# A change to a kernel

A Trainium2 kernel in raw Bass for eight cores. Each change is traced through the code before it is run; then its result is given, and at the end why.

## The reference

~~~python
import functools
import jax, jax.numpy as jnp
from jax import lax
import numpy as np
D_MODEL = 2048
BATCH = 4
SEQ = 2048
DEPTH = 1
DEC_BATCH = 128
DEC_SEQ = 8
PAST_LEN = 16384
PAGE_SIZE = 128
ATTN_WIDTH = D_MODEL // 2
CONV_CH = D_MODEL - ATTN_WIDTH
HEAD_DIM = 64
N_HEADS = ATTN_WIDTH // HEAD_DIM
N_KV_HEADS = max(1, N_HEADS // 4)
GROUP = N_HEADS // N_KV_HEADS
KV_WIDTH = N_KV_HEADS * HEAD_DIM
WINDOW = 128
BLOCK = 128
CONV_K = 3
D_FF = ((8 * D_MODEL // 3 + 255) // 256) * 256
IN_WIDTH = ATTN_WIDTH + 2 * KV_WIDTH + 3 * CONV_CH
SPLITS = [ATTN_WIDTH, ATTN_WIDTH + KV_WIDTH, ATTN_WIDTH + 2 * KV_WIDTH,
          ATTN_WIDTH + 2 * KV_WIDTH + CONV_CH, ATTN_WIDTH + 2 * KV_WIDTH + 2 * CONV_CH]
EPS = 1e-6
NEG = -1e30
kernel_name = "hymba_swa_sink_shortconv_convffn_step"
def _rmsnorm(x, g):
    xf = x.astype(jnp.float32)
    y = xf * lax.rsqrt(jnp.mean(xf * xf, axis=-1, keepdims=True) + EPS) * g.astype(jnp.float32)
    return y.astype(x.dtype)
def _alibi_slopes():
    h = jnp.arange(1, N_HEADS + 1, dtype=jnp.float32)
    return jnp.exp2(-8.0 * h / N_HEADS).reshape(N_KV_HEADS, GROUP)
def _sink_attend(q, k, v, dist, valid, sinks):
    s = jnp.einsum('...qkgd,...skd->...kgqs', q, k,
                   preferred_element_type=jnp.float32) * (HEAD_DIM ** -0.5)
    slopes = _alibi_slopes()[:, :, None, None]
    s = jnp.where(valid, s - slopes * dist, NEG)
    sink = sinks.astype(jnp.float32).reshape(N_KV_HEADS, GROUP)[:, :, None]
    m = jnp.maximum(jnp.max(s, axis=-1), sink)
    p = jnp.exp(s - m[..., None])
    denom = jnp.sum(p, axis=-1) + jnp.exp(sink - m)
    w = (p / denom[..., None]).astype(v.dtype)
    return jnp.einsum('...kgqs,...skd->...qkgd', w, v)
def _attend_prompt(q, k, v, sinks):
    b, t = q.shape[:2]
    nb = t // BLOCK
    qb = q.reshape(b, nb, BLOCK, N_KV_HEADS, GROUP, HEAD_DIM)
    def with_prev(a):
        a = a.reshape(b, nb, BLOCK, N_KV_HEADS, HEAD_DIM)
        prev = jnp.concatenate([jnp.zeros_like(a[:, :1]), a[:, :-1]], axis=1)
        return jnp.concatenate([prev, a], axis=2)
    qi = jnp.arange(BLOCK)[:, None]
    kj = jnp.arange(2 * BLOCK)[None, :]
    dist = qi - kj + BLOCK
    key_pos = jnp.arange(nb)[:, None, None] * BLOCK + kj[None] - BLOCK
    valid = (dist >= 0) & (dist <= WINDOW) & (key_pos >= 0)
    out = _sink_attend(qb, with_prev(k), with_prev(v), dist.astype(jnp.float32),
                       valid[:, None, None], sinks)
    return out.reshape(b, t, ATTN_WIDTH)
def _attend_sample(q, k, v, sinks, k_buf, v_buf):
    b, t = q.shape[:2]
    kk = jnp.concatenate([k_buf.astype(k.dtype), k], axis=1)
    vv = jnp.concatenate([v_buf.astype(v.dtype), v], axis=1)
    qi = jnp.arange(t)[:, None]
    kj = jnp.arange(WINDOW + t)[None, :]
    dist = qi + WINDOW - kj
    valid = (dist >= 0) & (dist <= WINDOW)
    out = _sink_attend(q.reshape(b, t, N_KV_HEADS, GROUP, HEAD_DIM), kk, vv,
                       dist.astype(jnp.float32), valid, sinks)
    return out.reshape(b, t, ATTN_WIDTH)
def _causal_dwconv(u, prev, w):
    t = u.shape[1]
    ext = jnp.concatenate([prev.astype(u.dtype), u], axis=1)
    out = w[0] * ext[:, 0:t]
    for j in range(1, CONV_K):
        out = out + w[j] * ext[:, j:j + t]
    return out, ext[:, t:]
def _layer(x, attend_fn, conv_prev, ffn_prev, g_attn_norm, w_in, attn_sinks, conv_w,
           g_out_attn, g_out_conv, w_out, g_ffn_norm, w_gate, w_up, ffn_conv_w, ffn_conv_b, w_down):
    b, t, _ = x.shape
    h = _rmsnorm(x, g_attn_norm)
    q, k, v, gate_b, gate_c, u_in = jnp.split(h @ w_in, SPLITS, axis=-1)
    k = k.reshape(b, t, N_KV_HEADS, HEAD_DIM)
    v = v.reshape(b, t, N_KV_HEADS, HEAD_DIM)
    attn = attend_fn(q, k, v, attn_sinks)
    conv_out, conv_state = _causal_dwconv(gate_c * u_in, conv_prev, conv_w)
    sconv = gate_b * conv_out
    mixed = jnp.concatenate([_rmsnorm(attn, g_out_attn), _rmsnorm(sconv, g_out_conv)], axis=-1)
    x = x + mixed @ w_out
    h = _rmsnorm(x, g_ffn_norm)
    a, ffn_state = _causal_dwconv(h @ w_gate, ffn_prev, ffn_conv_w)
    x = x + (jax.nn.silu(a + ffn_conv_b) * (h @ w_up)) @ w_down
    return x, k, v, conv_state, ffn_state
def setup_inputs(seed: int = 0) -> dict:
    key = jax.random.key(seed)
    ks = jax.random.split(key, 24)
    f32 = jnp.float32
    nrm = lambda k, shape, s=1.0: (jax.random.normal(k, shape, f32) * s).astype(f32)
    gain = lambda k, shape: 1.0 + 0.02 * jax.random.normal(k, shape, f32)
    return {
        "x_prompt": nrm(ks[0], (BATCH, SEQ, D_MODEL)),
        "x_sample": nrm(ks[1], (DEC_BATCH, DEC_SEQ, D_MODEL)),
        "cache_k_window": nrm(ks[2], (DEPTH, DEC_BATCH, WINDOW, N_KV_HEADS, HEAD_DIM)),
        "cache_v_window": nrm(ks[3], (DEPTH, DEC_BATCH, WINDOW, N_KV_HEADS, HEAD_DIM)),
        "state_conv": nrm(ks[4], (DEPTH, DEC_BATCH, CONV_K - 1, CONV_CH)),
        "state_ffn_conv": nrm(ks[5], (DEPTH, DEC_BATCH, CONV_K - 1, D_FF)),
        "g_attn_norm": gain(ks[6], (DEPTH, D_MODEL)),
        "w_in": nrm(ks[7], (DEPTH, D_MODEL, IN_WIDTH), D_MODEL ** -0.5),
        "attn_sinks": nrm(ks[8], (DEPTH, N_HEADS), 0.5),
        "conv_w": nrm(ks[9], (DEPTH, CONV_K, CONV_CH), CONV_K ** -0.5),
        "g_out_attn": gain(ks[10], (DEPTH, ATTN_WIDTH)),
        "g_out_conv": gain(ks[11], (DEPTH, CONV_CH)),
        "w_out": nrm(ks[12], (DEPTH, D_MODEL, D_MODEL), D_MODEL ** -0.5),
        "g_ffn_norm": gain(ks[13], (DEPTH, D_MODEL)),
        "w_gate": nrm(ks[14], (DEPTH, D_MODEL, D_FF), D_MODEL ** -0.5),
        "w_up": nrm(ks[15], (DEPTH, D_MODEL, D_FF), D_MODEL ** -0.5),
        "ffn_conv_w": nrm(ks[16], (DEPTH, CONV_K, D_FF), CONV_K ** -0.5),
        "ffn_conv_b": nrm(ks[17], (DEPTH, D_FF), 0.01),
        "w_down": nrm(ks[18], (DEPTH, D_FF, D_MODEL), D_FF ** -0.5),
        "g_final": gain(ks[19], (D_MODEL,)),
    }
def reference(x_prompt, x_sample, cache_k_window, cache_v_window, state_conv, state_ffn_conv,
              g_attn_norm, w_in, attn_sinks, conv_w, g_out_attn, g_out_conv, w_out,
              g_ffn_norm, w_gate, w_up, ffn_conv_w, ffn_conv_b, w_down, g_final):
    yp, ys = x_prompt, x_sample
    bp = x_prompt.shape[0]
    kwp, vwp, cvp, ffp = [], [], [], []
    kws, vws, cvs, ffs = [], [], [], []
    for l in range(DEPTH):
        w = (g_attn_norm[l], w_in[l], attn_sinks[l], conv_w[l], g_out_attn[l], g_out_conv[l],
             w_out[l], g_ffn_norm[l], w_gate[l], w_up[l], ffn_conv_w[l], ffn_conv_b[l], w_down[l])
        conv0 = jnp.zeros((bp, CONV_K - 1, CONV_CH), yp.dtype)
        ffn0 = jnp.zeros((bp, CONV_K - 1, D_FF), yp.dtype)
        yp, kp, vp, cp, fp = _layer(yp, _attend_prompt, conv0, ffn0, *w)
        kwp.append(kp[:, -WINDOW:])
        vwp.append(vp[:, -WINDOW:])
        cvp.append(cp)
        ffp.append(fp)
        att_s = functools.partial(_attend_sample, k_buf=cache_k_window[l], v_buf=cache_v_window[l])
        ys, k_s, v_s, c_s, f_s = _layer(ys, att_s, state_conv[l], state_ffn_conv[l], *w)
        kws.append(jnp.concatenate([cache_k_window[l].astype(k_s.dtype), k_s], axis=1)[:, -WINDOW:])
        vws.append(jnp.concatenate([cache_v_window[l].astype(v_s.dtype), v_s], axis=1)[:, -WINDOW:])
        cvs.append(c_s)
        ffs.append(f_s)
    y_prompt = _rmsnorm(yp, g_final)
    y_sample = _rmsnorm(ys, g_final)
    return (y_prompt, y_sample,
            jnp.stack(kwp), jnp.stack(vwp), jnp.stack(cvp), jnp.stack(ffp),
            jnp.stack(kws), jnp.stack(vws), jnp.stack(cvs), jnp.stack(ffs))
~~~

## The kernel

This version passes the check below. Parts that the changes do not touch are left out, as marked.

~~~python
import numpy as np
from contextlib import ExitStack
import concourse.bass as bass
import concourse.mybir as mybir
from concourse.bass_utils import run_bass_kernel_spmd
F32 = mybir.dt.float32
BF16 = mybir.dt.bfloat16
F16 = mybir.dt.float16
ALU = mybir.AluOpType
AF = mybir.ActivationFunctionType
AX = mybir.AxisListType
_ESZ = {F32: 4, BF16: 2, F16: 2}
# ... lines 13 to 16 left out
NC = 1154
# ... lines 18 to 21 left out
    __slots__ = ("eng", "fn", "deps", "dmadeps", "sig", "semval", "dma", "dsem", "dval", "prev_same_sem", "vc")
class Tracker:
# ... lines 24 to 38 left out
    def regions(self, ap):
# ... lines 40 to 47 left out
        ps, pn = pat[0]
# ... lines 49 to 58 left out
        while len(dims) > 1:
            st, cnt = dims[0]
# ... lines 61 to 65 left out
        ext = sum((c - 1) * abs(s) for s, c in dims)
        return [(name, p0, p0 + pn, s * esz, (s + ext + 1) * esz) for s in starts]
    def add(self, eng, fn, reads, writes, dma=None):
        op = _Op()
        op.eng = eng
# ... lines 71 to 86 left out
        for (name, p0, p1, b0, b1) in rregs:
# ... lines 88 to 91 left out
        for (name, p0, p1, b0, b1) in wregs:
# ... lines 93 to 102 left out
        for (name, p0, p1, b0, b1) in rregs:
# ... lines 104 to 149 left out
    def emit(self):
# ... lines 151 to 156 left out
        def wait(eng, sem, val):
            key = (eng, id(sem))
# ... lines 159 to 162 left out
        for op in self.ops:
            eng = op.eng
            need = []
            for e, j in op.deps.items():
                need.append((self.csem[e], self.ops[j].semval))
            for j in op.dmadeps:
                p = self.ops[j]
                need.append((p.dsem, p.dval))
            if op.dma is not None and op.prev_same_sem is not None:
                p = self.ops[op.prev_same_sem]
                need.append((p.dsem, p.dval))
# ... lines 174 to 192 left out
    def dma(self, q, out, in_, after=(), wr=()):
        eo = self.eobj[q]
        return self.add(q, lambda: eo.dma_start(out=out, in_=in_), [in_, *after], [out, *wr], dma=q)
    def mm(self, out, lhsT, rhs, start=True, stop=True, skip=False):
        nc = self.nc
        kw = {"skip_group_check": True} if skip else {}
        return self.add("pe", lambda: nc.tensor.matmul(out, lhsT, rhs, start=start, stop=stop, **kw), [lhsT, rhs], [out])
# ... lines 200 to 202 left out
    def act(self, out, in_, func, bias=None, scale=1.0, accum_out=None):
        nc = self.nc
        kw = {}
        rd = [in_]
        if bias is not None:
            kw["bias"] = bias
            if not isinstance(bias, (int, float)):
                rd.append(bias)
        if not isinstance(scale, (int, float)):
            rd.append(scale)
        kw["scale"] = scale
        wr = [out]
        if accum_out is not None:
            kw["accum_out"] = accum_out
            wr.append(accum_out)
        return self.add("act", lambda: nc.scalar.activation(out=out, in_=in_, func=func, **kw), rd, wr)
    def tt(self, eng, out, in0, in1, op):
        eo = self.eobj[eng]
        return self.add(eng, lambda: eo.tensor_tensor(out=out, in0=in0, in1=in1, op=op), [in0, in1], [out])
    def ts(self, eng, out, in0, s1, s2, op0, op1=None):
# ... lines 223 to 232 left out
    def stt(self, eng, out, in0, scalar, in1, op0, op1):
        eo = self.eobj[eng]
        rd = [in0, in1]
        if not isinstance(scalar, (int, float)):
            rd.append(scalar)
        return self.add(eng, lambda: eo.scalar_tensor_tensor(out=out, in0=in0, scalar=scalar, in1=in1, op0=op0, op1=op1), rd, [out])
    def copy(self, eng, out, in_):
        if eng == "act":
            nc = self.nc
            return self.add("act", lambda: nc.scalar.copy(out=out, in_=in_), [in_], [out])
        eo = self.eobj[eng]
        return self.add(eng, lambda: eo.tensor_copy(out=out, in_=in_), [in_], [out])
# ... lines 245 to 253 left out
V_GA, V_GF, V_GOC, V_CW, V_FW, V_FB, V_GN, V_N = 0, 16, 32, 40, 64, 196, 240, 256
# ... lines 255 to 266 left out
C_GA = C_SH + 16
# ... lines 268 to 271 left out
O_ONE = 1024
# ... lines 273 to 278 left out
O_Z = O_P + 74864
assert O_BC + 2688 <= O_WR and O_C + 9472 <= O_WR
TY = [(0, 258), (258, 514), (514, 770), (770, 1026), (1026, 1282)]
VT = [(0, 2)] + [(2 + 128 * i, 130 + 128 * i) for i in range(9)] + [(1154, 1282)]
# ... lines 283 to 296 left out
DSL = ((("U", 0), ("C", 0)), (("B", 0), ("U", 1)), (("Q", 4), ("Q", 5)), (("C", 1), ("B", 1)), (("Q", 6), ("Q", 7)),
# ... lines 298 to 300 left out
def build_nc(same_engine_sync=True):
    nc = bass.Bass("TRN2", target_bir_lowering=False)
    with ExitStack() as es:
        T = Tracker(nc, es, same_engine_sync=same_engine_sync)
# ... lines 305 to 325 left out
        x2_d = nc.dram_tensor("x2s", [16, 128, NC], F32).ap()
# ... lines 327 to 341 left out
        psall = es.enter_context(nc.psum_tensor("psb", [128, 4096], F32))
        psb = [psall[:, 512 * i:512 * i + 512] for i in range(8)]
        def V(off, shape, dt=F32):
            n = 1
            for s in shape:
                n *= s
            nb = n * _ESZ[dt]
            assert off % 4 == 0 and nb % 4 == 0 and off + nb <= ARENA_BYTES, (off, shape)
            a = arena[:, off // 4:(off + nb) // 4]
            if dt != F32:
                a = a.bitcast(dt)
            if len(shape) == 2:
                a = a.rearrange("p (a b) -> p a b", a=shape[0])
            elif len(shape) == 3:
                a = a.rearrange("p (a b c) -> p a b c", a=shape[0], b=shape[1])
            elif len(shape) == 4:
                a = a.rearrange("p (a b c d) -> p a b c d", a=shape[0], b=shape[1], c=shape[2])
            return a
# ... lines 360 to 367 left out
        onesf = V(O_ONE, [128])
# ... lines 369 to 371 left out
        def col(o):
            return cfv(o, 1)
# ... lines 374 to 405 left out
        mixedT = V(O_Z, [16, NC], F16)
        assert O_H2 == O_Z + 36928
        O_E = O_H2
        accB = V(O_H2 + 8192, [NC])
# ... lines 410 to 414 left out
        aS = V(O_H2 + 52696, [128])
# ... lines 416 to 431 left out
        def wput(i, dst, src, after=()):
# ... lines 433 to 454 left out
        def h_in(t, q):
            a, b = TY[t]
            W = b - a
# ... lines 458 to 469 left out
        def ssum(t, q):
            W = TY[t][1] - TY[t][0]
            T.mm(psb[7][:, 0:W], onesf, sqx[q % 2][:, 0, 0:W], start=(q == 0), stop=(q == 3))
        def rstd1(t):
            W = TY[t][1] - TY[t][0]
# ... lines 475 to 512 left out
        def v_ps(i, bk):
            c0, c1 = VT[i]
            o = 0 if i < 3 else 256 * ((i + 1) % 2)
            return psb[bk[i if i < 3 else 0]][0:c1 - c0, o:o + 256]
        def vq(t, q, bk):
            for i in v_tiles(t):
                c0, c1 = VT[i]
                for k in range(4 * q, 4 * q + 4):
                    T.mm(v_ps(i, bk), hT[:, k, c0:c1], wk(1, k, 0, 256), start=(k == 0), stop=(k == 15), skip=True)
        def v_post(t, bk):
            for i in v_tiles(t):
                c0, c1 = VT[i]
# ... lines 525 to 529 left out
        def v_task(t):
            bk = [rb()]
            for i in v_tiles(t):
                c0, c1 = VT[i]
# ... lines 534 to 536 left out
        def q_mm(qc, t, si, bank, k0=0, k1=16):
# ... lines 538 to 552 left out
        def osum(t, o_):
            W = OW[t]
# ... lines 555 to 557 left out
        def osums(t, n0=0, n1=4):
# ... lines 559 to 639 left out
        T.copy("dve", identh, ident)
        T.tt("dve", ST, ST, cfv(C_SK, 16), ALU.add)
        T.act(ST, ST, AF.Exp)
        T.tt("dve", SH, cfv(C_SH, 16), cfv(C_SK, 16), ALU.add)
        T.act(SH, SH, AF.Exp)
        T.tt("dve", STs.rearrange("p (c t) -> p c t", c=8), STs.rearrange("p (c t) -> p c t", c=8),
             bc_mid(cfv(C_SF, 8), 8), ALU.add)
        T.act(STs, STs, AF.Exp)
        T.dma("sp", goab, goa_d.partition_broadcast(128))
        abank = {"i": 0}
        def ab2():
            b = 4 + 2 * (abank["i"] % 2)
            abank["i"] += 1
            return b
        def load_cache(pr):
            T.dma("pool", KTs, ckt_d[pr].rearrange("p (a b) -> p a b", a=16))
            T.dma("pool", Vc.rearrange("p a b -> p (a b)"), cvt_d[pr])
        def att_S(pr, G, g):
            b0 = ab2()
            for op in range(2):
                for bl in range(2):
                    n = 2 * G + bl + 1
                    q0 = 2 + 128 * (n - 1)
                    k0 = 130 + 128 * (n - 1) - 128 * op
                    for half in range(2):
                        pb = 64 * half
                        T.mm(psb[b0 + half][:, (op * 2 + bl) * 128:(op * 2 + bl + 1) * 128],
                             KT[pb:pb + 64, pr, k0:k0 + 128], mixedT[pb:pb + 64, 4 * pr + g, q0 - 0:q0 + 128])
            def exps():
                for half in range(2):
                    h = 8 * pr + 4 * half + g
                    for op in range(2):
                        T.act(Ef_(half, g)[:, op * 256:op * 256 + 256],
                              psb[b0 + half][:, op * 256:op * 256 + 256], AF.Exp,
                              bias=col((C_BO if op == 0 else C_BP) + h), scale=0.125)
            def masks():
                m = cb[:, B_MF:B_MF + 512] if G == 0 else cb[:, B_M:B_M + 512]
                for half in range(2):
                    T.tt("dve", Ef_(half, g), Ef_(half, g), m, ALU.mult)
            return exps, masks
        def Ef_(half, g):
            return V(O_E + (half * 4 + g) * 1024, [512], BF16)
        ai = {"i": 0}
        def att_PV(pr, G, bl):
            n = 2 * G + bl + 1
            b0 = ab2()
            for g in range(4):
                for half in range(2):
                    j = 2 * pr + half
                    for op in range(2):
                        oo = psb[b0 + half][:, g * 65:g * 65 + 65]
                        lt = Ef_(half, g)[:, (op * 2 + bl) * 128:(op * 2 + bl + 1) * 128]
                        vt = n + 1 - op
                        T.mm(oo, lt, vtm[:, vt, j * 65:(j + 1) * 65], start=(op == 0), stop=(op == 1), skip=True)
            i_ = ai["i"] % 2
            ai["i"] += 1
            c0 = 2 + 128 * (n - 1)
            A_ = mixedT[:, 4 * pr:4 * pr + 4, c0:c0 + 128]
            def fin():
                for half in range(2):
                    dn = den[:, i_ * 8 + half * 4:i_ * 8 + half * 4 + 4]
                    v = psb[b0 + half][:, 0:260].rearrange("p (g d) -> p g d", g=4)
                    T.tt("dve", dn, v[:, :, 64], ST[:, 8 * pr + 4 * half:8 * pr + 4 * half + 4], ALU.add)
                    T.recip(dn, dn)
                    T.tt("dve", A_[:, :, 64 * half:64 * half + 64], v[:, :, 0:64], bc_mid(dn, 64), ALU.mult)
                T.act(junk.rearrange("p (g d) -> p g d", g=4), A_, AF.Square, accum_out=ssqA[:, n, pr:pr + 1])
            return fin
# ... lines 707 to 715 stand in the diff
                c0 = 2 + 128 * (n - 1)
# ... lines 717 to 722 stand in the diff
                T.tr(pt[:, g * m:(g + 1) * m], Abf[pr][0:m, g * 128:(g + 1) * 128], identh[0:m, 0:m])
            T.copy("act", mixedT[:, pr * 4:pr * 4 + 4, c0:c0 + m], pt[:, 0:4 * m].rearrange("p (g t) -> p g t", g=4))
        def halo_S(pr):
            b0 = ab2()
            for half in range(2):
                pb = 64 * half
                T.mm(psb[b0 + half][:, 0:8], KT[pb:pb + 64, pr, 2:130], mixedT[pb:pb + 64, 4 * pr:4 * pr + 4, 0:2])
                T.mm(psb[b0 + half][0:2, 8:16], KT[pb:pb + 64, pr, 0:2], mixedT[pb:pb + 64, 4 * pr:4 * pr + 4, 0:2])
            def soft():
                for half in range(2):
# ... lines 733 to 740 stand in the diff
            for g in range(4):
                for half in range(2):
                    j = 2 * pr + half
                    s = slice(half * 8 + g * 2, half * 8 + g * 2 + 2)
                    oo = psb[b0 + half][0:2, g * 65:g * 65 + 65]
                    T.mm(oo, EhO[:, s], vtm[:, 1, j * 65:(j + 1) * 65], start=True, stop=False, skip=True)
                    T.mm(oo, EhP[0:2, s], vtm[0:2, 0, j * 65:(j + 1) * 65], start=False, stop=True, skip=True)
# ... lines 748 to 750 left out
            def fin():
                for half in range(2):
                    dn = den[0:2, i_ * 8 + half * 4:i_ * 8 + half * 4 + 4]
                    v = psb[b0 + half][0:2, 0:260].rearrange("p (g d) -> p g d", g=4)
                    T.tt("dve", dn, v[:, :, 64], SH[0:2, 8 * pr + 4 * half:8 * pr + 4 * half + 4], ALU.add)
                    T.recip(dn, dn)
                    T.tt("dve", A3[0:2, :, half, :], v[:, :, 0:64], bc_mid(dn, 64), ALU.mult)
                T.act(junk[0:2], Ah[pr][0:2], AF.Square, accum_out=ssqA[0:2, 0, pr:pr + 1])
# ... lines 759 to 770 stand in the diff
            T.mm(pn[:, :], KT[pb:pb + 64, pr, 1154:1282], mixedT[pb:pb + 64, 4 * pr:4 * pr + 4, 1026:1154])
            def soft():
# ... lines 773 to 786 stand in the diff
            X, Y = psb[b0], psb[b0 + 1]
            for half in range(2):
                pb = 64 * half
                j = 2 * pr + half
                en = En[half].rearrange("p a b c -> p (a b c)")
                ec = Ec[half].rearrange("p a b c -> p (a b c)")
                T.mm(X[pb:pb + 64, :], vtm[:, 10, j * 65:j * 65 + 64], en, start=True, stop=False, skip=True)
                for s in range(16):
                    T.mm(X[pb:pb + 64, s * 32:(s + 1) * 32], Vc[:, s, pb:pb + 64], ec[:, s * 32:(s + 1) * 32],
                         start=False, stop=(s == 15), skip=True)
                T.mm(Y[pb:pb + 64, :], onesb, en, start=True, stop=False, skip=True)
                T.mm(Y[pb:pb + 64, :], onesb, ec, start=False, stop=True, skip=True)
            F, R = Af[0], Af[1]
# ... lines 800 to 808 stand in the diff
                          scale=col(C_GA + pr * 4 + g))
                T.act(sqS, F, AF.Square)
                sq4 = sqS.rearrange("p (s g t) -> p s g t", s=16, g=4)
                aV = aS.rearrange("p (s t) -> p s t", s=16)
# ... lines 813 to 816 left out
                    T.tt("pool", aV, aV, sq4[:, :, 1, :], ALU.add)
                T.tt("pool", aV, aV, sq4[:, :, 2, :], ALU.add)
                T.tt("pool", aV, aV, sq4[:, :, 3, :], ALU.add)
            return fin
# ... lines 821 to 828 stand in the diff
        PROD = (("P1", 0, 0), ("P2", 1, 2), ("P6", 0, 5), ("P5", 2, 1), ("P7", 0, 4), ("P3", 2, 3), ("P4", 0, 6))
        def wop(s, name, k):
# ... lines 831 to 838 left out
        def dmm(s, u, p):
            name, bi, q = PROD[p]
            W = OW[u]
            for k in range(8):
                r = OS[u][:, q - 4, k, :] if q > 3 else hT[:, 8 * (q // 2) + k, OA[u][q % 2]:OA[u][q % 2] + W]
                T.mm(psb[bank(s, u, bi)][:, 0:W], wop(s, name, k), r, start=(k == 0 and name in ("P1", "P2", "P5")),
# ... lines 845 to 855 left out
        def ub(c):
            return V(CB[UB[c]], [1188])
        def cbuf(c):
            return V(CB[CBf[c]], [1188])
        def bb(c):
            return V(CB[BB[c]], [1156])
        def x16(ap):
            return ap.rearrange("p (s t) -> p s t", s=16)
        def evict(s, u, p):
            name, bi, q = PROD[p]
            W = OW[u]
            ps = psb[bank(s, u, bi)][:, 0:W]
            sa, sb = [x[:, 0:W] for x in tE[u]]
            def put(ci, h, tmp):
                kind, c = DSL[s][ci]
                a = OA[u][h]
                lo = 2 if kind == "Q" and a == 126 else 0
                if kind == "Q":
                    parts = [(mixedT[:, c, a + lo - 128:a + W - 128], slice(lo, W), 0)]
                elif kind == "C" and a == 994:
                    parts = [(cbuf(c)[:, 868:1028], slice(0, 160), 0), (x16(cbuf(c)[:, 1028:1188])[:, :, 2:10], slice(160, 288), 1)]
                else:
                    buf = {"U": ub, "C": cbuf, "B": bb}[kind](c)
                    parts = [(buf[:, a - 126:a - 126 + W], slice(0, W), 0)]
                for o_, sl, g_ in parts:
                    i0, i1 = ps[:, sl], None if tmp is None else tmp[:, sl]
                    if g_:
                        i0 = x16(i0)
                        i1 = None if i1 is None else x16(i1)
                    if tmp is None:
                        T.copy("act", o_, i0)
                    else:
                        T.tt("dve", o_, i0, i1, ALU.add)
            if name in ("P1", "P5"):
                T.copy("act", sa, ps)
            elif name == "P6":
                T.copy("act", sb, ps)
# ... lines 893 to 895 left out
                put(1, 1, sa)
            elif name == "P3":
# ... lines 898 to 904 stand in the diff
            return x16(buf[:, 1028:1188])
        def conv(c):
            U, C = ub(c), cbuf(c)
            L = 1186
            def mulu():
                T.tt("dve", C[:, 0:1028], C[:, 0:1028], U[:, 0:1028], ALU.mult)
                T.tt("dve", ext(C)[:, :, 2:10], ext(C)[:, :, 2:10], x16(U[:, 1028:1156]), ALU.mult)
                T.copy("act", ext(C)[:, :, 0:2], scT[:, c, :].rearrange("p (s r) -> p s r", s=16))
            def tap0():
                T.act(U[:, 0:L], C[:, 0:L], AF.Copy, scale=col(V_CW + c))
                kept(c)
            def tap(j):
                T.stt("dve", U[:, 0:L], C[:, j:j + L], col(V_CW + 8 * j + c), U[:, 0:L], ALU.mult, ALU.add)
            return [mulu, tap0, lambda: tap(1), lambda: tap(2)]
        def kept(c):
            C = cbuf(c)
            T.copy("pool", cuk[:, c, 0:2], C[:, 1026:1028])
            T.copy("pool", cuk[:, c, 2:34].rearrange("p (s r) -> p s r", s=16), ext(C)[:, :, 8:10])
# ... lines 923 to 954 stand in the diff
        def later(n, f):
            queue.append([clock["n"] + n, f])
        def run_due():
            for it in [x for x in queue if x[0] <= clock["n"]]:
                queue.remove(it)
                it[1]()
# ... lines 961 to 990 stand in the diff
                later(1, samp_PV(st[2]))
# ... lines 992 to 998 stand in the diff
                EV.setdefault((s, q + n), []).append(f)
        where = {kc: s for s in range(NS) for kc in DSL[s]}
        for s in range(NS - 2):
            for q, n in ((8, 0), (9, 1), (10, 2), (12, 3)):
                at(s, q, lambda s=s, n=n: wsum(5 + s, n))
# ... lines 1004 to 1016 stand in the diff
            if s == 0:
                at(s, 0, lambda: load_cache(0))
# ... lines 1019 to 1029 stand in the diff
        last = []
        for s in range(NS - 2):
# ... lines 1032 to 1040 stand in the diff
        assert apos["i"] == len(att)
        def pair(b, W):
            return psall[:, b * 512:b * 512 + 1024].rearrange("p (h c) -> p h c", h=2)[:, :, 0:W]
        def conv7(u):
            U, C = ub(7), cbuf(7)
            c0, c1 = ((0, 578), (578, 1186))[u]
            def mulu():
                if u == 0:
                    T.tt("dve", C[:, 0:580], C[:, 0:580], U[:, 0:580], ALU.mult)
                else:
                    T.tt("dve", C[:, 580:1028], C[:, 580:1028], U[:, 580:1028], ALU.mult)
                    T.tt("dve", ext(C)[:, :, 2:10], ext(C)[:, :, 2:10], x16(U[:, 1028:1156]), ALU.mult)
                    T.copy("act", ext(C)[:, :, 0:2], scT[:, 7, :].rearrange("p (s r) -> p s r", s=16))
            def tap0():
                T.act(U[:, c0:c1], C[:, c0:c1], AF.Copy, scale=col(V_CW + 7))
                if u == 1:
                    kept(7)
# ... lines 1058 to 1076 stand in the diff
            for h in range(2):
                c = c0 + h * W
                T.mm(psb[2 * u + h][:, 0:W], onesf, accB[:, c:c + W], start=True, stop=False)
                T.mm(psb[2 * u + h][:, 0:W], onesf, bb(7)[:, c + 2:c + 2 + W], start=False, stop=True)
            ln = V(O_H2 + 48056, [2, 290])[:, :, 0:W]
            T.act(ln, pair(2 * u, W), AF.Ln, bias=epsc, scale=1.0 / 1024)
# ... lines 1083 to 1090 stand in the diff
        XE = [O_H2 + 5880, O_H2 + 12808, O_P + 63200, O_P + 51328] + [O_H2 + 28432 + i * RWB for i in range(3)]
        XM = [O_P + 12288 + i * RWB for i in range(5)]
        XH = [O_P + i * RWB for i in range(5)]
# ... lines 1094 to 1118 left out
        def wo_mm(i, h, k0, k1):
            oc, t = ROWS[i]
            a = TA[t][h]
            W = TW[t]
# ... lines 1123 to 1127 left out
        def wo_post(i):
            oc, t = ROWS[i]
            W = TW[t]
# ... lines 1131 to 1135 left out
            else:
                sq = sqw[i % 2][:, :, 0:W]
# ... lines 1138 to 1144 left out
            st = lambda q: T.dma(q, x2_d[oc][:, a:a + 2 * W], x2.rearrange("p h c -> p (h c)"),
# ... lines 1146 to 1154 left out
        def r2_calc(t, b):
            W = TW[t]
# ... lines 1157 to 1163 left out
        def hnorm(eng, t, q, k0=0, k1=8):
            W = TW[t]
            v = hq[t][:, q, k0:k1, 0:W]
            T.tt(eng, v, v, rps[t][:, q % 2].unsqueeze(1).to_broadcast([128, k1 - k0, W]), ALU.mult)
        def hsum(t, o_, a_, b_, eng="dve"):
            W = TW[t]
# ... lines 1170 to 1194 left out
        class BG:
# ... lines 1196 to 1206 left out
            def tick(self, used=0.0):
                self.now += 1
                self.credit = min(self.credit + self.rate - used, 1.0)
                while self.credit > 0:
                    held = set()
                    for n_, it in enumerate(self.q):
                        if it[3] in held:
                            continue
                        if it[0] <= self.now and self.done.get(it[3], -9) + it[4] <= self.now:
                            self.q.pop(n_)
                            self.credit -= it[1]
                            self.done[it[3]] = self.now
                            it[2]()
                            break
                        held.add(it[3])
                    else:
                        return
# ... lines 1224 to 1232 left out
        A_seq = [(s, 0, p) for s in (NS - 2, NS - 1) for p in range(7)]
        B_seq = [(s, 1, p) for s in (NS - 2, NS - 1) for p in range(7)]
        W_seq = [(i, h, 0, 8) for i in range(2) for h in range(2)]
        c6 = conv(6)
        aft = {}
        def on(u, n, *fns):
            aft.setdefault((u, n), []).extend(fns)
        for n, f in enumerate(c6):
            on(0, n, f)
        for n in range(4):
            on(0, 2 + n, lambda n=n: wsum(WINS - 1, n))
        for u in range(2):
            c7 = conv7(u)
            for n, f in enumerate(c7):
                on(u, 6 + n, f)
# ... lines 1248 to 1256 stand in the diff
        on(1, 6, lambda: wload(WINS + 2))
        on(1, 13, lambda: wload(WINS + 3), lambda: wload(WINS + 4))
        seq = []
        for n in range(7):
            seq += [A_seq[2 * n], A_seq[2 * n + 1], B_seq[n]]
        for n in range(7):
# ... lines 1263 to 1269 stand in the diff
                    wo_mm(*it)
# ... lines 1271 to 1282 stand in the diff
            xwload()
        assert not queue
# ... lines 1285 to 1294 left out
        for i in range(3, 32):
# ... lines 1296 to 1304 left out
            bg.tick()
            bg.tick()
# ... lines 1307 to 1323 left out
        def ext(buf):
            return buf[:, 1026:1186].rearrange("p (s t) -> p s t", s=16)
        PROD = (("P1", 0, 0), ("P2", 1, 2), ("P6", 0, 5), ("P5", 2, 1), ("P7", 0, 4), ("P3", 2, 3), ("P4", 0, 6))
        def wA(A, B, S, inplace):
            def f(name, k):
                if name == "P1":
                    return A[:, B[0] + k, 0:128]
                if name == "P2":
                    return A[:, B[1] + k, 0:128]
                if name == "P4":
                    return A[:, B[1] + k, 128:256]
                if name == "P5":
                    return A[:, B[0] + k, 128:256] if inplace else S[:, 3, k, :]
                return S[:, {"P6": 1, "P7": 0, "P3": 2}[name], k, :]
# ... lines 1338 to 1352 left out
        def gpost(kind, p, t):
            W = TW[t]
# ... lines 1355 to 1639 left out
        T.act(r3[1], r3[1], AF.Exp, scale=-0.5)
# ... lines 1641 to 1658 left out
        for oc in range(16):
            A = dA(24 + oc // 2)
            c0 = (oc % 2) * 128
# ... lines 1662 to 1732 left out
def kernel(x_prompt, x_sample, cache_k_window, cache_v_window, state_conv, state_ffn_conv,
# ... lines 1734 to 1771 left out
    for half in range(2):
# ... lines 1773 to 1785 left out
    for c in range(8):
        b, half = c // 2, c % 2
# ... lines 1788 to 1794 left out
        cv = cv_all[16 * c:16 * (c + 1)]
# ... lines 1796 to 1817 left out
    R = res.results
# ... lines 1819 to 1829 left out
        b, half = c // 2, c % 2
# ... lines 1831 to 1852 left out
~~~

## The check

Each version is built for the chip and then run in the instruction-level simulator with its race detector on. The run must end, and the outputs must be finite and agree with the reference within bounds. A version can fail by a data race, a semaphore race, a deadlock, NaN or inf, wrong values, a read of memory that it has not written, or a refusal by the build. The simulator fills memory that was never written with NaN and refuses most reads of bytes that still belong to an earlier tile.

## Change 1, to the kernel above

~~~diff
--- before.py
+++ after.py
@@ -707,9 +707,13 @@
         def rA_calc(n0, n1, np_=128):
             l_ = lnA[0:np_, n0:n1]
             T.tt("dve", l_, ssqA[0:np_, n0:n1, 0], ssqA[0:np_, n0:n1, 1], ALU.add)
+            later(2, lambda: rA_act(l_, n0, n1, np_))
+        def rA_act(l_, n0, n1, np_):
             T.act(l_, l_, AF.Ln, bias=epsc[0:np_], scale=1.0 / 1024)
             T.act(rAc[0:np_, n0:n1], l_, AF.Exp, scale=-0.5)
         def a_norm(n, pr):
+            assert not pend[pr]
+            mark(pr, 1)
             if n == 0:
                 T.stt("dve", Abf[pr][0:2], Ah[pr][0:2], rAc[0:2, 0:1], goab[0:2, pr * 512:(pr + 1) * 512], ALU.mult, ALU.mult)
             else:
@@ -717,6 +721,7 @@
                 T.stt("dve", Abf[pr].rearrange("p (g d) -> p g d", g=4), mixedT[:, 4 * pr:4 * pr + 4, c0:c0 + 128], rAc[:, n:n + 1],
                       goab[:, pr * 512:(pr + 1) * 512].rearrange("p (g d) -> p g d", g=4), ALU.mult, ALU.mult)
         def trans(n, pr):
+            mark(pr, -1)
             pt = psb[ab2()].bitcast(F16)
             m, c0 = (2, 0) if n == 0 else (128, 2 + 128 * (n - 1))
             for g in range(4):
@@ -733,8 +738,11 @@
                     s = slice(pr * 16 + half * 8, pr * 16 + half * 8 + 8)
                     T.stt("dve", eho[:, half * 8:half * 8 + 8], psb[b0 + half][:, 0:8], 0.125, cfv(C_HO, 32)[:, s], ALU.mult, ALU.add)
                     T.stt("dve", ehp[0:2, half * 8:half * 8 + 8], psb[b0 + half][0:2, 8:16], 0.125, cfv(C_HP, 32)[0:2, s], ALU.mult, ALU.add)
+                later(2, soft2)
+            def soft2():
                 T.act(EhO, eho, AF.Exp)
                 T.act(EhP[0:2], ehp[0:2], AF.Exp)
+                mark("HS", -1)
             return soft
         def halo_PV(pr):
             b0 = ab2()
@@ -759,12 +767,13 @@
             return fin
         Ec = [V(O_E + i * 1024, [16, 4, 8], BF16) for i in range(2)]
         En = [V(O_E + 2048 + i * 1024, [16, 4, 8], BF16) for i in range(2)]
-        sS = V(O_E + 4096, [512])
+        sSs = [V(O_E + 4096 + i * 2048, [512]) for i in range(2)]
         sqS = V(O_E + 6144, [512])
         def samp_S(pr, half):
             b0 = ab2()
             pb = 64 * half
             pc, pn = psb[b0], psb[b0 + 1]
+            sS = sSs[half]
             for s in range(16):
                 T.mm(pc[:, s * 32:(s + 1) * 32], KTs[pb:pb + 64, s, :],
                      mixedT[pb:pb + 64, 4 * pr:4 * pr + 4, 1026 + 8 * s:1034 + 8 * s])
@@ -773,14 +782,17 @@
                 kv = 2 * pr + half
                 T.stt("dve", sS.rearrange("p (s q) -> p s q", s=16), pc[:, :].rearrange("p (s q) -> p s q", s=16), 0.125,
                       cfv(C_SC + kv * 32, 32).unsqueeze(1).to_broadcast([128, 16, 32]), ALU.mult, ALU.add)
-                T.act(Ec[half].rearrange("p a b c -> p (a b c)"), sS, AF.Exp)
+                later(2, lambda: T.act(Ec[half].rearrange("p a b c -> p (a b c)"), sS, AF.Exp))
                 for g in range(4):
                     h = 8 * pr + 4 * half + g
                     T.act(En[half][:, :, g, :], pn[:, g * 128:(g + 1) * 128].rearrange("p (s t) -> p s t", s=16), AF.Exp,
                           bias=col(C_BN + h), scale=0.125)
+                later(3, soft2)
+            def soft2():
                 m = maskN.rearrange("p (s t) -> p s t", s=16)
                 for g in range(4):
                     T.tt("dve", En[half][:, :, g, :], En[half][:, :, g, :], m, ALU.mult)
+                mark("SS", -1)
             return soft
         def samp_PV(pr):
             b0 = ab2()
@@ -800,9 +812,15 @@
             def fin():
                 T.tt("dve", F.rearrange("p (s q) -> p s q", s=16), Y[:, :].rearrange("p (s q) -> p s q", s=16),
                      STs[:, pr * 32:(pr + 1) * 32].unsqueeze(1).to_broadcast([128, 16, 32]), ALU.add)
+                later(2, fin1)
+            def fin1():
                 T.act(R, F, AF.Ln)
                 T.act(R, R, AF.Exp, scale=-1.0)
+                later(2, fin2)
+            def fin2():
                 T.tt("dve", F, X[:, :], R, ALU.mult)
+                later(2, fin3)
+            def fin3():
                 Fv = F.rearrange("p (s g t) -> p g s t", s=16, g=4)
                 for g in range(4):
                     T.act(mixedT[:, pr * 4 + g, 1026:1154].rearrange("p (s t) -> p s t", s=16), Fv[:, g], AF.Copy,
@@ -821,8 +839,12 @@
         def samp_r():
             ps = psb[ab2()][:, 0:128]
             T.mm(ps, onesf, aS)
+            later(2, lambda: samp_r2(ps))
+        def samp_r2(ps):
             T.act(rS, ps, AF.Ln, bias=epsc, scale=1.0 / 1024)
             T.act(rS, rS, AF.Exp, scale=-0.5)
+            later(2, samp_r3)
+        def samp_r3():
             m = mixedT[:, 0:8, 1026:1154]
             T.tt("dve", m, m, rS.unsqueeze(1).to_broadcast([128, 8, 128]), ALU.mult)
         NS = len(DSL)
@@ -898,7 +920,7 @@
                 put(0, 1, sb)
             elif s == NS - 1:
                 c0, c1 = (2, 290) if u == 0 else (580, 868)
-                T.tt("dve", bb(7)[:, c0:c1], ps[:, W - c1 + c0:W], ub(7)[:, c0 - 2:c1 - 2], ALU.mult)
+                T.tt("dve", mixedT[:, 15, c0 - 2:c1 - 2], ps[:, W - c1 + c0:W], ub(7)[:, c0 - 2:c1 - 2], ALU.mult)
             else:
                 put(1, 0, None)
         def ext(buf):
@@ -923,32 +945,41 @@
         def bmul(c):
             B, A_ = bb(c), ub(c)
             def mul():
-                T.tt("dve", B[:, 2:1028], B[:, 2:1028], A_[:, 0:1026], ALU.mult)
-                T.tt("dve", x16(B[:, 1028:1156]), x16(B[:, 1028:1156]), ext(A_)[:, :, 0:8], ALU.mult)
-            def mix():
-                T.act(mixedT[:, 8 + c, :], B[:, 2:1156], AF.Copy, scale=col(V_GOC + c))
+                bmulx(c, 2, 1156)
             def sq():
-                if c == 0:
-                    T.act(accB, B[:, 2:1156], AF.Square)
-                else:
-                    T.act(B[:, 2:1156], B[:, 2:1156], AF.Square)
-                    T.tt("pool", accB, accB, B[:, 2:1156], ALU.add)
-            return [mul, mix, sq]
+                bsq(c, 2, 1156)
+            return [mul, sq]
+        def bmulx(c, c0, c1):
+            B, A_, m = bb(c), ub(c), mixedT[:, 8 + c]
+            if c0 < 1028:
+                e = min(c1, 1028)
+                T.tt(BM, m[:, c0 - 2:e - 2], B[:, c0:e], A_[:, c0 - 2:e - 2], ALU.mult)
+            if c1 > 1028:
+                T.tt(BM, x16(m[:, 1026:1154]), x16(B[:, 1028:1156]), ext(A_)[:, :, 0:8], ALU.mult)
+        def bsq(c, c0, c1):
+            m = mixedT[:, 8 + c, c0 - 2:c1 - 2]
+            if c == 0:
+                T.act(accB[:, c0 - 2:c1 - 2], m, AF.Square)
+                return
+            T.act(bb(c)[:, c0:c1], m, AF.Square)
+            if c < 7:
+                T.tt("pool", accB[:, c0 - 2:c1 - 2], accB[:, c0 - 2:c1 - 2], bb(c)[:, c0:c1], ALU.add)
+        BM = "dve"
         def att_seq(pr):
             out = []
             for G in range(4):
                 for g in range(4):
-                    out.append((2.6, "S", pr, G, g))
-                out.append((1.5, None))
-                out.append((1.5, "PV", pr, G, 0))
-                out.append((1.5, "PV", pr, G, 1))
+                    out.append((2.1 if pr == 0 else 2.6, "S", pr, G, g))
+                f = 1.2 if pr == 0 else 1.5
+                out += [(f, None), (f, "PV", pr, G, 0), (f, "PV", pr, G, 1)]
                 if pr == 1:
                     out.append((1.0, "R", 2 * G + 1))
-                out.append((1.0, None))
+                out.append((1.0 if pr else 0.8, None))
                 if G == 0 and pr == 1:
-                    out += [(1.0, "HS", 0), (1.0, "HP", 0), (1.0, "HS", 1), (1.0, "HP", 1), (1.0, "HR")]
+                    out += [(1.0, "HS", 0), (4.0, None), (1.0, "HP", 0), (1.0, "HS", 1), (4.0, None), (1.0, "HP", 1), (1.0, "HR")]
                 if G == 2 - pr:
-                    out += [(2.0, "SS", pr, 0), (2.0, "SS", pr, 1), (2.0, None), (3.0, "SP", pr)]
+                    f = 0.8 if pr == 0 else 1.0
+                    out += [(2.5 * f, "SS", pr, 0), (2.5 * f, "SS", pr, 1), (5.0 * f, None), (3.0 * f, "SP", pr), (4.0 * f, None)]
             return out
         queue = []
         clock = {"n": 0}
@@ -961,30 +992,38 @@
         def norms(n):
             later(2, lambda: a_norm(n, 0))
             later(3, lambda: a_norm(n, 1))
-            later(4, lambda: trans(n, 0))
-            later(5, lambda: trans(n, 1))
+            later(6, lambda: trans(n, 0))
+            later(7, lambda: trans(n, 1))
+        pend = {"S": 0, "SS": 0, "HS": 0, 0: 0, 1: 0}
+        def open_(st):
+            return not pend.get({"PV": "S", "SP": "SS", "HP": "HS", "HS": "HS"}.get(st[1]), 0)
+        def mark(key, d):
+            pend[key] += d
         def step(st):
             kind = st[1]
+            if kind in ("S", "SS", "HS"):
+                mark(kind, 1)
             if kind is None:
                 return
             if kind == "S":
                 ex, mk = att_S(*st[2:])
                 ex()
                 later(2, mk)
+                later(2, lambda: mark("S", -1))
             elif kind == "PV":
                 later(1, att_PV(*st[2:]))
             elif kind == "R":
                 n = st[2]
                 later(2, lambda: rA_calc(n, n + 2))
-                later(2, lambda: norms(n))
-                later(5, lambda: norms(n + 1))
+                later(4, lambda: norms(n))
+                later(8, lambda: norms(n + 1))
             elif kind == "HS":
                 later(1, halo_S(st[2]))
             elif kind == "HP":
                 later(1, halo_PV(st[2]))
             elif kind == "HR":
                 later(2, lambda: rA_calc(0, 1, 2))
-                later(2, lambda: norms(0))
+                later(4, lambda: norms(0))
             elif kind == "SS":
                 later(1, samp_S(st[2], st[3]))
             else:
@@ -992,7 +1031,7 @@
                 if st[2] == 0:
                     later(3, lambda: load_cache(1))
                 else:
-                    later(4, samp_r)
+                    later(12, samp_r)
         EV = {}
         def at(s, q, *fns):
             for n, f in enumerate(fns):
@@ -1004,13 +1043,12 @@
         for c in range(6):
             s0 = max(where["U", c], where["C", c]) + 1
             cv = conv(c)
-            at(s0, 0, cv[0], cv[1])
-            at(s0, 3, cv[2])
-            at(s0, 4, cv[3])
+            for q, f in zip((0, 2, 4, 5), cv):
+                at(s0, q, f)
             s1 = where["B", c] + 1
-            if s1 < NS:
-                q = 6 if s1 == s0 else 1
-                at(s1, q, *bmul(c))
+            q = 7 if s1 == s0 else 1
+            for n, f in enumerate(bmul(c)):
+                at(s1, q + 2 * n, f)
         for s in range(NS):
             if s < NS - 2:
                 at(s, 13, lambda s=s: wload(s + 7))
@@ -1019,11 +1057,11 @@
         att = att_seq(0) + att_seq(1)
         apos = {"i": 0, "w": 0.0}
         AW = sum(x[0] for x in att)
-        AQ = 12 * 14 - 8
+        AQ = 12 * 14 - 4
         def tick(frac):
             clock["n"] += 1
             run_due()
-            while apos["i"] < len(att) and apos["w"] < AW * frac:
+            while apos["i"] < len(att) and apos["w"] < AW * frac and open_(att[apos["i"]]):
                 apos["w"] += att[apos["i"]][0]
                 step(att[apos["i"]])
                 apos["i"] += 1
@@ -1032,9 +1070,9 @@
             for q in range(14):
                 p, u = q // 2, q % 2
                 dmm(s, u, p)
-                tick((14 * s + q + 1) / AQ)
                 if last:
                     evict(*last.pop())
+                tick((14 * s + q + 1) / AQ)
                 last.append((s, u, p))
                 for f in EV.get((s, q), ()):
                     f()
@@ -1058,19 +1096,6 @@
             def tap(j):
                 T.stt("dve", U[:, c0:c1], C[:, c0 + j:c1 + j], col(V_CW + 8 * j + 7), U[:, c0:c1], ALU.mult, ALU.add)
             return [mulu, tap0, lambda: tap(1), lambda: tap(2)]
-        def bmulx(c, c0, c1):
-            B, A_ = bb(c), ub(c)
-            if c0 < 1028:
-                e = min(c1, 1028)
-                T.tt("dve", B[:, c0:e], B[:, c0:e], A_[:, c0 - 2:e - 2], ALU.mult)
-            if c1 > 1028:
-                T.tt("dve", x16(B[:, 1028:1156]), x16(B[:, 1028:1156]), ext(A_)[:, :, 0:8], ALU.mult)
-        def bmix(c, c0, c1):
-            B = bb(c)
-            T.act(mixedT[:, 8 + c, c0 - 2:c1 - 2], B[:, c0:c1], AF.Copy, scale=col(V_GOC + c))
-            T.act(B[:, c0:c1], B[:, c0:c1], AF.Square)
-            if c == 6:
-                T.tt("pool", accB[:, c0 - 2:c1 - 2], accB[:, c0 - 2:c1 - 2], B[:, c0:c1], ALU.add)
         def rB(u):
             W = TW[u]
             c0 = TA[u][0]
@@ -1083,8 +1108,9 @@
             T.act(accB[:, c0:c0 + 2 * W].rearrange("p (h c) -> p h c", h=2), ln, AF.Exp, scale=-0.5)
         def mixn(eng, k0, k1, u):
             a, b = ((0, 578), (578, 1154))[u]
-            m = mixedT[:, k0:k1, a:b]
-            T.tt(eng, m, m, accB[:, a:b].unsqueeze(1).to_broadcast([128, k1 - k0, b - a]), ALU.mult)
+            for k in range(k0, k1):
+                m = mixedT[:, k, a:b]
+                T.stt(eng, m, m, col(V_GOC + k - 8), accB[:, a:b], ALU.mult, ALU.mult)
         WOU = [(0, 0), (1, 0), (2, 0), (3, 0), (0, 1), (1, 1), (4, 0), (5, 0), (2, 1), (6, 0), (3, 1), (7, 0),
                (4, 1), (5, 1), (6, 1), (7, 1)]
         ROWS = [(2 * s_ + e_, t_) for s_, t_ in WOU for e_ in range(2)]
@@ -1248,9 +1274,9 @@
             h1 = ((290, 580), (868, 1156))[u]
             fu = ((2, 580), (580, 1156))[u]
             h0 = ((2, 290), (580, 868))[u]
-            on(u, 11, lambda h1=h1: bmulx(7, *h1), lambda h1=h1: bmix(7, *h1))
-            on(u, 12, lambda fu=fu: bmulx(6, *fu), lambda fu=fu: bmix(6, *fu))
-            on(u, 13, lambda h0=h0: bmix(7, *h0))
+            on(u, 11, lambda h1=h1: bmulx(7, *h1), lambda h1=h1: bsq(7, *h1))
+            on(u, 12, lambda fu=fu: bmulx(6, *fu), lambda fu=fu: bsq(6, *fu))
+            on(u, 13, lambda h0=h0: bsq(7, *h0))
         on(0, 13, xwload, lambda: later(1, lambda: rB(0)))
         for k in range(8):
             on(0, 13, lambda k=k: later(2 + k // 2, lambda: mixn("dve", 8 + k, 9 + k, 0)))
@@ -1263,7 +1289,6 @@
             seq.append(B_seq[7 + n])
             if n in (1, 2, 3, 4):
                 seq.append(W_seq[n - 1])
-        queue.clear()
         for it in seq + [None]:
             if it is not None:
                 if len(it) == 4:
@@ -1271,12 +1296,14 @@
                 else:
                     dmm(*it)
             clock["n"] += 1
-            run_due()
+            todo = []
             if last:
                 s, u, p = last.pop()
                 evict(s, u, p)
-                for f in aft.get((u, 7 * (s - NS + 2) + p), ()):
-                    f()
+                todo = aft.get((u, 7 * (s - NS + 2) + p), ())
+            run_due()
+            for f in todo:
+                f()
             if it is not None and len(it) == 3:
                 last.append(it)
         for _ in range(13):
~~~

### Trace

1. The hunks in order.
 - `rA_calc` splits off `rA_act`, two ticks later. `a_norm`/`trans` gain `pend` marks on `Abf[pr]`.
 - `halo_S` splits off `soft2` (EhO, EhP).
 - `sS` becomes `sSs[half]`. `samp_S` defers its exp and its mask.
 - `samp_PV.fin` becomes fin, fin1, fin2, fin3, two ticks apart, over banks X and Y and over F, R, sqS.
 - `samp_r` is split in three.
 - The last slot's evict writes `mixedT[:, 15]` instead of `bb(7)`.
 - `bmul` writes the product straight to `mixedT[:, 8+c]`; `bsq` squares from there.
 - `att_seq` gets new weights. `norms` puts trans at 6 and 7. `open_`, `mark` and `pend` are new; `norms(n+1)` moves to 8, `samp_r` to 12.
 - The conv and bmul events move. AQ becomes 164. Evict runs before tick.
 - `bmulx`/`bmix` go from the tail, and `mixn` takes the `V_GOC` gain. The tail uses `bsq`, drops `queue.clear()` and runs evict before `run_due`.

2. Do the three `rA` steps stay in order? With R stepped at tick t: rA_calc t+2, rA_act t+4, norms(n) t+4, a_norm t+6 and t+7. `rAc` is written before it is read. `eho`: HS at t, soft t+1, soft2 t+3, HP five units later. Both close.

3. Can `assert not pend[pr]` fire? norms(n) at t+4 gives trans(n,0) at t+10 and trans(n,1) at t+11. norms(n+1) at t+8 gives a_norm(n+1,0) at t+10 and a_norm(n+1,1) at t+11. In each of these ticks the trans was queued at t+4 and the a_norm at t+8, and `run_due` walks the queue in order, so the -1 comes before the +1. HR comes 14 units after R1, so norms(0) falls at about t+18, after trans(2,1) at t+15. The assertion holds.

4. `sSs[1]` is `O_E + 6144`, the address of `sqS`, and it ends at `O_E + 8192`, where `accB` begins. Each half's sS is written by soft and read two ticks later; sqS is written only in fin3, after SP. `Ef_(1,2)` and `Ef_(1,3)` also lie on 6144 to 8192. For pr=0, SP at t has fin3 at t+7; the next S with g=2 comes 2.4+3.2+4.2 = 9.8 units after SP. No overlap.

5. The pace. For pr=0 a G costs 8.4+3.6+0.8 = 12.8, four make 51.2, plus 13.6 for the samples: 64.8. For pr=1: 16.9×4 = 67.6, plus 13 for the halo and 17 for the samples: 97.6. AW = 162.4, AQ = 164, so 0.99024 units per tick. A step with w units before it runs at the first T with w < 0.99024·T.

6. Does pr=1 start before Q6 and Q7 exist? S g=2 has w = 70.0, so T=71, which is s=5, q=0. Reading the printed `DSL`, slot 4 is (Q6, Q7). The last slot 4 evict is of q=13, done in iteration s=5, q=0, and it now precedes `tick`. g=3 has w=72.6, T=74. Closed by the evict/tick swap.

7. `evict` for the last slot: u=0 gives mixedT columns 0:288 and then `bsq(7, 2, 290)` on the same columns; u=1 gives 578:866 and `bsq(7, 580, 868)`. h1 is covered by `bmulx(7, 290, 580)` and (868, 1156). `rB` then sums accB and bb(7), the squares. The gain left out of `mixedT` comes back in `mixn` with `col(V_GOC + k - 8)`. The algebra agrees. Buffer sharing behind `CB` is left out and not judged.

8. The fin chain holds PSUM longer: `fin` reads Y at SP+1, but `T.tt("dve", F, X[:, :], R, ALU.mult)` now reads X in fin2, at SP+1+2+2 = SP+5. X is `psb[b0]` from `ab2()`, which alternates 4 and 6. Does a second later `ab2()` call come before SP+5?

9. For pr=0 the callers after SP are S steps. The first comes 5.6 units later, so at SP+5 at the earliest, after `run_due`; it takes the other pair. Closed.

10. For pr=1 `trans` also calls `ab2()`. At G=1 the list runs R, None, SS, SS, None, SP, with w:
 - R: 64.8+16.9+13+10.4+4.5 = 109.6, so T=111.
 - second SS: 109.6+1+1+2.5 = 114.1, T=116; its soft2 is at 120, so SP is not blocked by `open_`.
 - SP: 109.6+12 = 121.6, and 121.6/0.99024 = 122.8, T=123.

11. The queue around it, with n=3:
 - norms(3) at 115: trans at 121 and 122, before SP.
 - norms(4) at 111+8 = 119: a_norm at 121 and 122, `trans(4,0)` at 125, `trans(4,1)` at 126.
 - SP at 123 takes pair b0; fin at 124; fin1 at 126; fin2 at 128.
 The `ab2()` order is SP (b0), trans(4,0) (the other pair), trans(4,1) (b0 again). At 126 `pt = psb[ab2()].bitcast(F16)` is X itself, and four `T.tr` calls write 4·128 fp16 = 1024 bytes, X's columns 0 to 255, on all 128 partitions.

12. Does anything save X? F holds Y + STs, and no line copies X out before fin2. The tracker works from declared reads and writes in emission order: it orders trans(4,1) before fin2's read and so makes the read of the wrong data well ordered. The Trainium skill's PSUM page says a transpose of 2-byte elements never accumulates and overwrites, so half of X is pairs of fp16 values. Read as fp32 they stay finite: a high half from a finite fp16 of modest size does not give exponent 255. Before the change X was read in the same fin at SP+1 (tick offset one), so no such window existed.

13. Where the damage goes: columns 0 to 255 of F are (s, g, t) with 32 per sample, so 8 of the core's 16 samples have wrong pr=1 attention. fin3 puts it into `mixedT[:, 4..7, 1026:1154]` and into aS; from there it reaches `w_out` and y_sample.

14. Other places: the tail without `queue.clear()` carries trans(7) and trans(8) to tick 177 (R at 162); the first wo_mm comes at tick 192, after them. `apos` reaches the end at T=163.

15. Forecast: the build and the run complete with all accesses ordered, but the sample outputs come from a PSUM bank overwritten between ticks 123 and 128. This follows from fixed emission order, so it is certain on every run. Finite wrong values are expected.

Verdict before the run: it gives wrong values (chance of passing: 4 in 100).

### Result

The version gave wrong values.

~~~text
output 0 (4, 2048, 2048): relative error 1.523e-03 (under 2e-2 is asked for); farthest at (2, 539, 746): 0.6099278330802917 for 0.6192286014556885
output 1 (128, 8, 2048): relative error 1.590e-01 (under 2e-2 is asked for); farthest at (5, 3, 392): -1.3144396543502808 for 1.081602931022644
output 2 (1, 4, 128, 4, 64): relative error 2.924e-04 (under 2e-2 is asked for); farthest at (0, 0, 11, 3, 18): -2.4276950359344482 for -2.42637300491333
output 3 (1, 4, 128, 4, 64): relative error 3.602e-04 (under 2e-2 is asked for); farthest at (0, 1, 81, 1, 26): 1.311482310295105 for 1.3130754232406616
output 4 (1, 4, 2, 1024): relative error 1.313e-03 (under 2e-2 is asked for); farthest at (0, 3, 1, 876): 3.3865935802459717 for 3.400371789932251
output 5 (1, 4, 2, 5632): relative error 1.636e-03 (under 2e-2 is asked for); farthest at (0, 2, 1, 3424): -0.7492495179176331 for -0.7576764225959778
output 6 (1, 128, 128, 4, 64): relative error 7.340e-05 (under 2e-2 is asked for); farthest at (0, 4, 124, 0, 5): 0.8964393734931946 for 0.8978034257888794
output 7 (1, 128, 128, 4, 64): relative error 9.018e-05 (under 2e-2 is asked for); farthest at (0, 95, 125, 3, 40): -1.1878509521484375 for -1.1860860586166382
output 8 (1, 128, 2, 1024): relative error 1.312e-03 (under 2e-2 is asked for); farthest at (0, 68, 0, 63): 8.96792984008789 for 8.9812650680542
output 9 (1, 128, 2, 5632): relative error 1.526e-01 (under 2e-2 is asked for); farthest at (0, 17, 0, 2552): -0.4369070529937744 for 1.5187716484069824
~~~

## Trying a fix

Step 11 found it: `trans(4,1)` takes the `samp_PV` pair at tick 126, before `fin2` reads `X` at 128. Outputs 1 (1.590e-01) and 9 (1.526e-01) carry it; their farthest samples, 5 and 17, are local samples 5 and 1, inside the overwritten columns. Reserving the pair keeps the split.

~~~diff
--- before.py
+++ after.py
@@ -647,9 +647,9 @@
         T.act(STs, STs, AF.Exp)
         T.dma("sp", goab, goa_d.partition_broadcast(128))
-        abank = {"i": 0}
+        abank = {"i": 0, "held": None}
         def ab2():
             b = 4 + 2 * (abank["i"] % 2)
             abank["i"] += 1
-            return b
+            return 10 - b if b == abank["held"] else b
         def load_cache(pr):
             T.dma("pool", KTs, ckt_d[pr].rearrange("p (a b) -> p a b", a=16))
@@ -797,4 +797,5 @@
         def samp_PV(pr):
             b0 = ab2()
+            abank["held"] = b0
             X, Y = psb[b0], psb[b0 + 1]
             for half in range(2):
@@ -820,4 +821,5 @@
             def fin2():
                 T.tt("dve", F, X[:, :], R, ALU.mult)
+                abank["held"] = None
                 later(2, fin3)
             def fin3():
~~~

While the pair is held, `trans(4,1)` goes to the other pair, whose only recent user, `trans(4,0)`, has already emitted its copy at 125. The hold ends at 128 and the next `S` comes at 130. The counter still advances once per call, so every later bank choice is unchanged. `samp_r` holds its bank from 135 to 137 with one other call at 136, so it needs no hold. The remaining risk is a sample fault hidden by this one, likely small. Chance of passing: 92 in 100.

The patched version passed the check.

The run confirms that reserving the pair through `fin2` restores the sample outputs, with all of the deferrals kept; the patched version was not run on a chip. It cures the fault. In exchange, `trans(4,1)` reuses the pair of `trans(4,0)` and so waits for its copy. `samp_r` stays without a hold and is safe only by its count of calls, which no run tested alone.

## Why change 1 failed

The rule is one of allocation order: a bank from a blind two-way rotation belongs to its consumer only until the second later `ab2()` call, and nothing in `ab2()` asks whether the last read has been emitted. This comes from the code; the skill's PSUM page adds that a 2-byte transpose overwrites. Before the change X was read in the same `fin`, one tick after SP, too soon for a second call. A chip would be harmed too (not run): the program itself overwrites X before reading it.

The trace in hindsight. The forecast before the first run was right. Steps 8, 10 and 11 decided it, and their ticks recount correctly.

Step 6 closes on a false reason, "Closed by the evict/tick swap": the P3 branch completes Q6 with `put(0, 1, sb)`. Its second half (q=11) is evicted at q=12 of slot 4, tick 69, and g=2 is stepped at 71. Q7 is completed at tick 71 and g=3 is stepped at 74, so neither order of evict and tick endangers them.

Step 12's ordering claim rests on tracker lines left out, and the `CB` sharing in step 7 was left open. The patched version keeps the shared `mixedT` and `mixn` rewrite and passes, which speaks against a fault there.

To carry over. When a consumer of a PSUM bank is deferred by ticks while banks come from a blind two-way rotation, list every allocation between the producer and the last read, including those queued earlier by other tasks, and check that the second one is emitted only after the last read, or is sent to a pair whose own last read has already been emitted.
